# A change to a kernel

A Trainium2 kernel in raw Bass. Each change is traced through the code before it is run; then its result is given, and at the end why.

## The inputs

From the reference program:

~~~python
D_MODEL = 1024
BATCH = 1
SEQ = 512
DEPTH = 2
GRID_W = 64
CTX_LEN = 256
N_Q_HEADS = 8
N_KV_HEADS = 2
GQA_GROUP = N_Q_HEADS // N_KV_HEADS
HEAD_DIM = 128
ATTN_WIDTH = N_Q_HEADS * HEAD_DIM
KV_WIDTH = N_KV_HEADS * HEAD_DIM
ROPE_THETA = 10000.0
ROPE_FREQS = HEAD_DIM // 4
Q_BLOCK = 128
ATTN_SCALE = 1.0 / math.sqrt(HEAD_DIM)
GMLP_WIDTH = D_MODEL
GMLP_GROUPS = 4
GMLP_GROUP_DIM = GMLP_WIDTH // GMLP_GROUPS
CHUNK = 128
CONV_WIDTH = D_MODEL
CONV_KERNEL = 31
CONV_PAD = CONV_KERNEL // 2
N_BRANCHES = 3
D_FF = 4 * D_MODEL
EPS = 1e-6
Q_OFF = 0
K_OFF = Q_OFF + ATTN_WIDTH
V_OFF = K_OFF + KV_WIDTH
GU_OFF = V_OFF + KV_WIDTH
GV_OFF = GU_OFF + GMLP_WIDTH
CG_OFF = GV_OFF + GMLP_WIDTH
GATE_OFF = CG_OFF + 2 * CONV_WIDTH
IN_COLS = GATE_OFF + N_BRANCHES * D_MODEL
DEPTH_2 = 1
HEAD_DIM_2 = 64
GDN_HEADS = 6
GDN_CONV = 4
GDN_CHUNK = 64
GDN_WIDTH = GDN_HEADS * HEAD_DIM_2
NSA_HEADS = 6
NSA_KV_HEADS = 2
NSA_GROUP = NSA_HEADS // NSA_KV_HEADS
CMP_LEN = 32
WINDOW = 512
def setup_inputs(seed=0):
    out = dict(first_inputs(seed))
    for name, value in second_inputs(seed + 1).items():
        if name != "x":
            out[name + "_2"] = value
    return out
def setup_inputs(seed=0):
    import zlib
    import numpy as np
    out = dict(_drawn_inputs(seed))
    spreads = {}
    factors = {'ctx': 4.208,
     'q_norm_g': 8.0,
     'k_norm_g': 8.0,
     'conv_b': 7.147,
     'conv_norm_b': 8.0,
     'norm_mix_2': 5.479,
     'gdn_norm_2': 8.0,
     'nsa_q_norm_2': 8.0,
     'nsa_k_norm_2': 8.0,
     'cmp_pos_2': 6.276,
     'norm_ffn_2': 4.411}
    for name, (base, spread) in spreads.items():
        noise = np.random.default_rng([zlib.crc32(name.encode()), seed]).standard_normal(out[name].shape)
        drawn = base * np.exp(spread * noise) if base else spread * noise
        out[name] = __import__('jax').numpy.asarray(drawn.astype(out[name].dtype))
    for name, factor in factors.items():
        out[name] = (out[name] * factor).astype(out[name].dtype)
    return out
~~~

## The kernel

This version passes the check below. Parts that the changes do not touch are left out, as marked.

~~~python
from contextlib import ExitStack
import numpy as np
import concourse.bass as bass
from concourse import mybir
F32 = mybir.dt.float32
ALU = mybir.AluOpType
ACT = mybir.ActivationFunctionType
AX = mybir.AxisListType
P = 128
DM = 1024
KT = DM // P
TOK, CTX = 512, 256
NALL = TOK + CTX
MT, CT = TOK // P, CTX // P
AT = MT + CT
DEPTH = 2
HEADS, KVH, HD = 8, 2, 128
CONVK = 31
PAD = CONVK // 2
COLS = 512
NVEC = CONVK + 8
GW = (TOK + 2 * PAD) + (CTX + 2 * PAD)
# ... lines 23 to 25 left out
    def __init__(self, sem, per_run, base=0):
        self.sem, self.per_run, self.base = sem, per_run, base
    def at(self, run, n):
        return self.sem, self.base + sum(self.per_run[:run]) + n
class Chain:
    def __init__(self, engine, sem):
        self.engine, self.sem, self.n, self.turn, self.per_turn = engine, sem, 0, 0, 0
    def link(self, instruction):
        instruction.then_inc(self.sem, 1)
        self.n += 1
        self.engine.wait_ge(self.sem, self.n + self.turn)
# ... lines 37 to 39 left out
    def meet(self, back=0):
        self.engine.wait_ge(self.sem, self.n - back + self.turn)
    def enter(self, i, steps):
        self.turn, self.entry, self.steps = i * steps, self.n, steps
    def leave(self, turns):
        assert self.n - self.entry == self.steps, (self.n - self.entry, self.steps)
        self.turn, self.n = 0, self.entry + turns * self.steps
def build_program(nc, t, out):
    ctx = ExitStack()
    with ctx:
# ... lines 50 to 53 left out
        def signal(name, *per_run, after=None):
            if after is not None:
                return Signal(after.sem, per_run, after.base + sum(after.per_run))
            return Signal(semaphore(name), per_run)
        x = sbuf("x", [P, AT, DM])
        ht = sbuf("ht", [P, KT, NALL])
        ring = sbuf("ring", [P, 2, KT, COLS])
        ra = sbuf("ra", [P, KT * NALL])
        rb = sbuf("rb", [P, KT * NALL])
        kvt = sbuf("kvt", [P, AT * COLS + KVH * NALL])
        kv = kvt[:, 0:AT * COLS].rearrange("p (a b) -> p a b", a=AT)
        kt = kvt[:, AT * COLS:].rearrange("p (a b) -> p a b", a=KVH)
        rc = sbuf("rc", [P, KT * NALL + (KT + 1) * GW])
        RD = KT * NALL
        ident = sbuf("ident", [P, P])
        rope = sbuf("rope", [P, MT, HD])
        vec = sbuf("vec", [P, KT, NVEC])
# ... lines 71 to 82 left out
        psum = ctx.enter_context(nc.psum_tensor("psum", [P, 8 * 512], F32))
        mods = nc.dram_tensor("mods", (DEPTH, 2, 6 * DM), F32, kind="Internal").ap()
        def bank(b, n=512, at=0):
            return psum[:, b * 512 + at:b * 512 + at + n]
        q_cm = ra[:, :].rearrange("p (k n) -> p k n", k=KT)
        y_tm = ra[:, :].rearrange("p (t d) -> p t d", t=AT)
        q_tm = rb[:, :].rearrange("p (b t d) -> p b t d", b=2, t=AT)
        acc = rb[:, :].rearrange("p (k n) -> p k n", k=KT)
        xn_b = rb[:, :].rearrange("p (t d) -> p t d", t=AT)
        u_cm = rc[:, 0:RD].rearrange("p (k n) -> p k n", k=KT)
        gv_tm = rc[:, RD:2 * RD].rearrange("p (t d) -> p t d", t=AT)
        PT = rb[:, 0:AT * TOK].rearrange("p (k n) -> p k n", k=AT)
# ... lines 95 to 101 left out
        last_gates = ra[:, 0:4 * NALL].rearrange("p (j n) -> p j n", j=4)
        def gate_of(b, j):
            return last_gates[:, j % 4, :] if b == 2 and j >= 4 else gate4[:, j % 4, :]
        SN, SG, SY, SQ = 0, 6, 12, 24
        def conv_slot(j, start, n):
            return rc[:, bass.ds(RD + j * GW + start, n)]
        NT = [AT, MT]
        LATE0, LATE_B, LATE = 12, 11, 20
        s_const_in = signal("const_in", 16 * 2)
        s_x_in = signal("x_in", 16 * 2)
        s_c_in = signal("c_in", 16 * 2)
        s_vecs_in = signal("vecs_in", *[16 * 8] * DEPTH)
# ... lines 114 to 120 stand in the diff
        s_c_silu = signal("c_silu", 1)
        s_c_turned = signal("c_turned", 1)
        s_c_ready = signal("c_ready", 1)
        s_ada_ps = signal("ada_ps", 4)
        s_ada_sb = signal("ada_sb", 4)
        s_late_in = signal("late_in", 32 * LATE)
# ... lines 127 to 132 left out
        s_cols_ps = signal("cols_ps", 2, 1)
        s_cols_ready = signal("cols_ready", *[1] * (DEPTH + 1))
        s_vec_sb = signal("vec_sb", 1, after=s_ada_sb)
        s_cols2_ready = signal("cols2_ready", 1)
        NORM_T = [AT, AT, AT, MT, MT, MT]
        s_norm_rms = signal("norm_rms", *NORM_T)
        s_norm_xn = signal("norm_xn", *NORM_T)
        s_norm_ps = signal("norm_ps", *NORM_T)
        s_norm_ht = signal("norm_ht", *NORM_T)
        s_norm_hi = signal("norm_hi", *NORM_T)
        s_pre_in = signal("pre_in", *[16 * 2] * DEPTH)
        QT = [AT * 3, MT * 2 + AT]
        s_qkv_ps = signal("qkv_ps", *QT)
        s_qkv_sb = signal("qkv_sb", *QT)
# ... lines 147 to 210 left out
        QKV_LATE = [1, 2, 4, 5, 7, 8, 10, 11, 13, 14, 16, 17]
        def late_at(n):
            w = rc[:, RD:RD + KT * COLS]
            piece = [rc[:, RD + (KT + i) * COLS:RD + (KT + i + 1) * COLS] for i in range(4)]
            return w.rearrange("p (k n) -> p k n", k=KT), piece[0], piece[1][0:2, :], piece[2 + n % 2][0:2, :]
        def late_source(n):
            return (0, n + 4) if n < 8 else (1, n - 8)
        MLP_BLOCKS = ([("up", 0), ("up", 1), ("down", 0)]
                      + [b for e in range(2, 8) for b in (("up", e), ("down", e - 1))] + [("down", 7)])
# ... lines 220 to 225 stand in the diff
            for kind, e in MLP_BLOCKS:
                at[kind, e] = range(seen, seen + (2 if kind == "up" else n // 2))
                seen = at[kind, e].stop
            return at
        def mlp_loaded(run, kind, e):
            b = mlp_first[run] + MLP_BLOCKS.index((kind, e))
# ... lines 232 to 234 left out
        def group(n, e):
            return rc[:, 3072 * (e % 2):3072 * (e % 2) + 4 * n * P].rearrange("p (k n) -> p k n", k=4)
        def group_s(n, e):
            at = kvt[:, 0:3 * n * P] if e == 7 else rc[:, 2 * RD - 1024:2 * RD - 1024 + 3 * n * P]
# ... lines 239 to 241 left out
        W_SUMS = rc[:, RD + 2048:RD + 2048 + 3072]
        def up_s(e):
            return (ra[:, 0:3072] if e == 1 else W_SUMS).rearrange("p (m k n) -> p m k n", m=3, k=4)
        def down_t(e):
            return (W_SUMS if e == 7 else rb[:, 3072:6144]).rearrange("p (m k n) -> p m k n", m=3, k=2)
        def down_block(slot):
            return ring[:, slot, :, :].rearrange("p a b -> p (a b)").rearrange("p (k n) -> p k n", k=4)
        def aside(m, n):
            return rc[:, RD + 512 * m:RD + 512 * m + n]
        def mlp_pe(pe, take, run):
# ... lines 252 to 255 left out
            for kind, e in MLP_BLOCKS:
                slot = take()
# ... lines 258 to 262 left out
                for q, g in enumerate(units_of[kind, e]):
                    a, b, c, d = mlp_set(g)
                    if kind == "up":
                        lo, hi = slice(q * P, q * P + P), slice(256 + q * P, 256 + q * P + P)
                        sums, turned, w, depth, width = up_s(e), tokens_t(n), ring[:, slot, :, :], 4, half
# ... lines 268 to 271 left out
                        b11, b12 = ([ht[:, k, at] for k in range(4)] for at in (ht1, ht2))
                        b21, b22 = ([ht[:, 4 + k, at] for k in range(4)] for at in (ht1, ht2))
                    else:
                        lo, hi = slice(q * P, q * P + P), slice(half + q * P, half + q * P + P)
                        h, w, depth, width = group(n, e), down_block(slot), 2, COLS
# ... lines 277 to 281 left out
                        b11, b12 = ([w[:, k, at:at + COLS] for k in range(2)] for at in (0, COLS))
                        b21, b22 = ([w[:, 2 + k, at:at + COLS] for k in range(2)] for at in (0, COLS))
                    def multiply(to, left, right):
                        for k in range(depth):
                            last = pe.matmul(bank(to, width), left[k], right[k], start=k == 0, stop=k == depth - 1)
# ... lines 287 to 308 left out
        def mlp_act(fn, act, ch, run, add_pair=None, norm_pair=None):
# ... lines 310 to 312 left out
            for kind, e in MLP_BLOCKS:
                for q, g in enumerate(units_of[kind, e]):
                    a, b, c, d = mlp_set(g)
                    width = half if kind == "up" else COLS
# ... lines 317 to 319 left out
                    fn(aside(0, width), bank(c, width)).then_inc(s_pr_cp.sem, 1)
# ... lines 321 to 323 left out
                    fn(aside(1, width), bank(a, width)).then_inc(s_pr_cp.sem, 1)
# ... lines 325 to 339 left out
        def mlp_dve(dve, ch, run, into, early=None, before_last=None, add_pair=None, norm_pair=None):
# ... lines 341 to 344 left out
            def up_sums(e):
                slot, loaded = mlp_loaded(run, "up", e)
# ... lines 347 to 353 left out
            def token_sums():
                t_ = tokens_t(n)
                b11, b12, b21, b22 = ht[:, 0:4, 0:half], ht[:, 0:4, half:2 * half], ht[:, 4:8, 0:half], ht[:, 4:8, half:2 * half]
                dve.wait_ge(*s_norm_ht.at(2 * run + 1, n))
                tt(t_[:, 0, :, :], b12, b11, ALU.subtract).then_inc(s_ht_t.sem, 1)
                dve.wait_ge(*s_norm_hi.at(2 * run + 1, n))
# ... lines 360 to 364 left out
            def down_sums(e):
                slot, loaded = mlp_loaded(run, "down", e)
# ... lines 367 to 471 left out
        PJW = 1822
# ... lines 473 to 697 left out
        def second_act(act, ch, fn, root, norm_root, norm_out):
# ... lines 699 to 716 left out
            for c in range(9):
# ... lines 718 to 721 left out
                if c == 8:
                    act.wait_ge(*s_sm_dve.at(0, 5))
                    fn(ss[:, SQ:SQ + 48], ss[:, SQ:SQ + 48], ACT.Sqrt, bias=eps[:, 0:1]).then_inc(s_sm_act.sem, 1)
# ... lines 725 to 815 left out
            fn(ss[:, SQ + 36:SQ + 60], ss[:, SQ + 36:SQ + 60], ACT.Sqrt, scale=1.0 / D2, bias=eps[:, 0:1]).then_inc(s_sm_act.sem, 1)
# ... lines 817 to 870 left out
        def second_pe(pe, take, turn, norm_turn, product, token_major):
# ... lines 872 to 876 left out
            pe.wait_ge(*s_norm_ht.at(4, MT))
            pe.wait_ge(*s_norm_hi.at(4, MT))
# ... lines 879 to 906 left out
            turn(bank(3, 64), rb[0:64, 2432:2560]).then_inc(s_col2_ps.sem, 1)
            for c in range(9):
                if c % 3 == 0:
                    slot = take()
                if c >= 2:
                    pe.wait_ge(*s_cv_sb.at(0, c - 1))
                product(2 * (c % 2), slot, c % 3, ht, M).then_inc(s_cv_ps.sem, 1)
# ... lines 914 to 1008 left out
            def compress(level, u):
# ... lines 1010 to 1043 left out
                if (level, u) == (3, 7):
                    pe.wait_ge(*s_sm_dve.at(0, 7))
                    turn(bank(7, 32), ckd).then_inc(s_ckt_ps.sem, 1)
# ... lines 1047 to 1193 left out
            pe.wait_ge(*s_wo_in.at(0, 16 * 6))
# ... lines 1195 to 1200 left out
        def second_dve(dve, ch, norm_row, norm_out):
# ... lines 1202 to 1465 left out
            for u in range(NUNITS):
                i, g, br = nsa[u]
                n = (i + 1) * P
                c_ = rstd[:, SQ + 2 * (u % 4):SQ + 2 * (u % 4) + 2]
                dve.wait_ge(*s_ns_e.at(0, u + 1))
                ch.link(dve.reciprocal(c_, ss[:, SQ + 2 * (u % 4):SQ + 2 * (u % 4) + 2]))
# ... lines 1472 to 1479 left out
            for i in range(MT):
                o_, at = by_head(qkv2[:, i, 0:384]), SQ + 36 + 6 * i
# ... lines 1482 to 1491 left out
            for c in range(2):
                for i in range(MT):
                    dve.wait_ge(*s_xw_ps.at(0, 4 * c + i + 1))
                    xs = x[:, i, c * COLS:(c + 1) * COLS]
                    tt(xs, xs, bank(4 + i), ALU.add).then_inc(s_x_mid_part.sem, 1)
                    if c:
                        norm_row(5, i, i, xn_b)
                        if i >= 2:
                            norm_out(5, 1, i - 2)
                if c == 0:
                    up_sums, token_sums, products = mlp_dve(
                        dve, ch, DEPTH, lambda i, c: x[:, i, c * COLS:(c + 1) * COLS])
                    dve.wait_ge(*s_x_mid_part.at(0, MT))
                    up_sums(0)
            norm_out(5, 1, MT - 2)
            norm_out(5, 1, MT - 1)
# ... lines 1508 to 1515 left out
        def _(sp):
            loaded = [0]
            def fetch(src, freed, width=COLS, sixteen=False, four=False):
                slot = loaded[0] % 2
                loaded[0] += 1
                if freed:
                    sp.wait_ge(*freed)
                dst = ring[:, slot, :, 0:width]
                if sixteen:
                    dst = ring[:, slot, :, :].rearrange("p a b -> p (a b)").rearrange("p (t n) -> p t n", t=16)
                if four:
                    dst = down_block(slot)
                sp.dma_start(dst, src).then_inc(wl[slot], 16)
            def mlp(w1, w2, run, freed):
                mlp_first[run] = loaded[0]
                units_of = mlp_units(FN[run])
                for i, (kind, e) in enumerate(MLP_BLOCKS):
                    done = freed[i] if i < 2 else s_pr_ps.at(run, 7 * units_of[MLP_BLOCKS[i - 2]].stop)
                    if kind == "up":
                        fetch(cols(w1, 0)(e), done)
                    else:
                        fetch(w2[e * COLS:(e + 1) * COLS, :].rearrange("(t p) n -> p t n", p=P), done, four=True)
                return [s_pr_ps.at(run, 7 * units_of["down", e].stop) for e in (6, 7)]
            for l in range(DEPTH):
                n = NT[l]
# ... lines 1541 to 1549 stand in the diff
                cgb, cga = cols(w, CG_OFF + DM), cols(w, CG_OFF)
                fetch(q(0), free[0])
                fetch(q(1), free[1])
                fetch(q(2), s_qkv_ps.at(l, n))
                fetch(gu(0), s_qkv_ps.at(l, 2 * n))
                fetch(gu(1), s_qkv_ps.at(l, 2 * n + AT))
                fetch(gv(0), s_gu_ps.at(l, 4))
                fetch(gv(1), s_gu_ps.at(l, 8))
                fetch(cgb(0), s_gv_ps.at(l, n))
                fetch(cgb(1), s_gv_ps.at(l, 2 * n))
                fetch(cga(0), s_cgb_ps.at(l, 4))
                fetch(cga(1), s_cgb_ps.at(l, 8))
                gate_free, out_free = s_cga_ps.at(l, 4), s_cga_ps.at(l, 8)
                for b, (gi, wo) in enumerate(((1, "w_gmlp_o"), (0, "w_attn_o"))):
                    for c in range(2):
                        fetch(cols(w, GATE_OFF + gi * DM)(c), gate_free)
                        fetch(cols(t[wo][l], 0)(c), out_free)
                        gate_free, out_free = s_bg_ps.at(3 * l + b, 4 * c + 4), s_bo_ps.at(3 * l + b, 4 * c + 4)
                fetch(cols(w, GATE_OFF + 2 * DM)(0), gate_free)
                fetch(cols(w, GATE_OFF + 2 * DM)(1), out_free)
                for c in range(2):
                    fetch(cols(t["w_conv_o"][l], 0)(c), s_bg_ps.at(3 * l + 2, 4 * c + 4))
                for c in range(2):
                    fetch(cols(t["w_out"][l], 0)(c), s_bo_ps.at(3 * l + 2, 4 * c + 4))
                after_mlp = mlp(t["w_ff1"][l], t["w_ff2"][l], l, (s_y_ps.at(l, n), s_y_ps.at(l, 2 * n)))
            w = t["w_in_2"][0].rearrange("(t p) n -> p t n", p=P)
            fetch(w[:, :, QKV:QKV + COLS], after_mlp[0])
            for i, freed in enumerate((after_mlp[1], s_pj_ps.at(0, 4), s_cv_ps.at(0, 3))):
                fetch(w[:, :, i * 384:(i + 1) * 384], freed, 384)
            for i, freed in ((1, s_cv_ps.at(0, 6)), (2, s_cv_ps.at(0, 9)), (3, s_pj_ps.at(0, 8))):
                width = min(COLS, PJW - i * COLS)
                fetch(w[:, :, QKV + i * COLS:QKV + i * COLS + width], freed, width)
            for i, freed in enumerate((s_nsa_ss.at(0, 1), s_pj_ps.at(0, 16))):
                fetch(t["cmp_w1_2"][0, i].rearrange("(t d) n -> d t n", d=P), freed, sixteen=True)
            for c in range(2):
                slot, n = loaded[0] % 2, slice(c * COLS, (c + 1) * COLS)
                loaded[0] += 1
                sp.wait_ge(*s_hc_ps.at(0, 1))
                out_rows = t["w_out_2"][0][:, n].rearrange("(t p) n -> p t n", p=P)
                pairs = t["w_out_2"][0][3 * P:6 * P, n].rearrange("(e g d) n -> e d g n", e=2, g=PAIRS)
                for e in range(2):
                    sp.dma_start(ring[D2 * e:D2 * e + D2, slot, 3:6, :], pairs[e]).then_inc(s_wo_in.sem, 16)
                sp.dma_start(ring[:, slot, 0:3, :], out_rows[:, 0:3, :]).then_inc(s_wo_in.sem, 16)
                sp.dma_start(ring[:, slot, 6:8, :], out_rows[:, 6:8, :]).then_inc(wl[slot], 16)
            mlp(t["w_ffn1_2"][0], t["w_ffn2_2"][0], DEPTH, (s_xw_ps.at(0, 4), s_xw_ps.at(0, 8)))
            for q, g in enumerate(mlp_units(MT)["down", 7]):
                sp.wait_ge(*s_pr_out.at(DEPTH, g + 1))
                sp.dma_start(out[:, q:MT:2, :], x[:, q:MT:2, :]).then_inc(s_out_stored.sem, 16)
            sp.wait_ge(*s_out_stored.at(0, 16 * 2))
        @block.gpsimd
        def _(pool):
# ... lines 1601 to 1608 left out
            load(x[:, MT:AT, :], t["ctx"][0].rearrange("(t p) d -> p t d", p=P), s_x_in)
            def late_load(k):
# ... lines 1611 to 1617 left out
                load(bias, t["ada_b"][l:l + 1, block * COLS:(block + 1) * COLS].to_broadcast([2, COLS]), s_late_in)
            def late_store(k):
                l, block = late_source(k)
                pool.wait_ge(*s_late_row.at(0, k + 1))
                load(mods[l, :, block * COLS:(block + 1) * COLS], late_at(k)[2], s_late_out)
# ... lines 1623 to 1629 left out
            for l in range(DEPTH):
# ... lines 1631 to 1633 left out
                load(rc[0:CONVK, 0:DM], t["conv_w"][l], s_vecs_in)
                for r, v in enumerate(("mix_pre_g", "gmlp_norm_g", "conv_b", "conv_norm_g", "conv_norm_b",
                                       "ffn_pre_g")):
                    load(rc[CONVK + r:CONVK + r + 1, 0:DM], t[v][l:l + 1, :], s_vecs_in)
# ... lines 1638 to 1640 left out
                if l == 0:
                    pool.wait_ge(*s_norm_ps.at(0, AT))
# ... lines 1643 to 1675 left out
                pool.wait_ge(*s_norm_ht.at(2 * l + 1, n))
                pool.wait_ge(*s_norm_hi.at(2 * l + 1, n))
                if l == 0:
                    late_columns(1, (0, 1, 3, 4))
                for r, g in enumerate((("mix_pre_g", "ffn_pre_g") if l == 0 else ("norm_mix_2", "norm_ffn_2"))):
                    if l:
                        pool.wait_ge(*s_cols_ready.at(1, 1))
# ... lines 1683 to 1693 left out
        def _(act):
# ... lines 1695 to 1697 left out
            def root(at, n, width, name):
                fn(ss[:, at:at + n], ss[:, at:at + n], ACT.Sqrt, scale=1.0 / width, bias=eps[:, 0:1]).then_inc(name.sem, 1)
# ... lines 1700 to 1702 left out
            def norm_out(run, part, k):
                i = NORM_ORDER[run][k]
                v = i // MT
                act.wait_ge(*s_norm_ps.at(run, k + 1))
                for j in range(4):
                    last = fn(ht[:, j, i * P:(i + 1) * P], bank(2 * (k % 2), P, j * P), ACT.Identity,
                              scale=fused[:, part, j, v:v + 1], bias=modc[:, 2 * part, j, v:v + 1])
                last.then_inc(s_norm_ht.sem, 1)
            def post_root(run, i, k, junk):
                fn(junk, y_tm[:, i, :], ACT.Square, accum_out=ss[:, SY + i:SY + i + 1]).then_inc(s_y_sq.sem, 1)
# ... lines 1713 to 1722 left out
            def attention(l):
# ... lines 1724 to 1739 left out
                for u in range(len(us)):
# ... lines 1741 to 1743 left out
                    if u - 1 in heads:
                        head(heads.index(u - 1))
# ... lines 1746 to 1749 left out
            def conv_squares(l, tiles):
                for j in tiles:
# ... lines 1752 to 1761 left out
            def conv_silu(l):
                for j in range(KT):
                    act.wait_ge(*s_normed.at(l, j + 1))
                    for v, (a, m) in enumerate(streams(l)):
                        last = fn(u_cm[:, j, a:a + m], conv_slot(j, v * (TOK + 2 * PAD), m), ACT.Silu,
                                  scale=vec[:, j, CONVK + 3:CONVK + 4], bias=vec[:, j, CONVK + 4:CONVK + 5])
# ... lines 1768 to 1784 left out
            fn(rb[0:2, 0:DM], rb[0:2, 0:DM], ACT.Silu).then_inc(s_c_silu.sem, 1)
            for l in range(DEPTH):
                n = NT[l]
                if l == 0:
                    act.wait_ge(*s_x_in.at(0, 32))
                    act.wait_ge(*s_consts.at(0, 1))
# ... lines 1791 to 1801 stand in the diff
                            act.wait_ge(*s_qkv_red.at(l, g - 7))
                        fn(ra[:, 512 * (g % 8):512 * (g % 8) + 512], bank(4 + g % 4), ACT.Square).then_inc(s_qkv_sb.sem, 1)
                        if l == 0 and g in QKV_LATE:
                            late_stage(QKV_LATE.index(g))
                        g += 1
                act.wait_ge(*s_qkv_red.at(l, g))
                root(SQ, 4 * 2 * n + 2 * AT, HD, s_qkv_rms)
# ... lines 1809 to 1812 left out
                for g in range(2 * n):
                    c, i = divmod(g, n)
                    act.wait_ge(*s_gv_ps.at(l, g + 1))
                    fn(gv_tm[:, i, c * COLS:(c + 1) * COLS], bank(4 + g % 4), ACT.Gelu_apprx_tanh).then_inc(s_gv_sb.sem, 1)
                act.wait_ge(*s_gv_sb.at(l, 2 * n))
                for i in range(n):
                    ch.link(fn(rc[:, 2 * RD:2 * RD + DM], gv_tm[:, i, :], ACT.Square,
# ... lines 1820 to 1860 left out
                for g in range(2 * n):
                    c, i = divmod(g, n)
                    act.wait_ge(*s_y_ps.at(l, g + 1))
                    fn(y_tm[:, i, c * COLS:(c + 1) * COLS], bank(4 + g % 4)).then_inc(s_y_sb.sem, 1)
                    if c:
                        act.wait_ge(*s_y_sb.at(l, g + 1))
                        post_root(2 * l, i, i, rc[:, RD:RD + DM])
                        act.wait_ge(*s_x_added.at(2 * l, i + 1))
                        norm_root(2 * l + 1, i, i, rc[:, RD:RD + DM])
                        if i == 2 and l == 0:
                            act.wait_ge(*s_cols2_ready.at(0, 1))
                        if i >= 2:
                            norm_out(2 * l + 1, 1, i - 2)
                norm_out(2 * l + 1, 1, n - 2)
                norm_out(2 * l + 1, 1, n - 1)
                def add_pair(q):
                    for k, i in enumerate((q, n // 2 + q)):
                        post_root(2 * l + 1, i, 2 * q + k, rb[:, 3072:3072 + DM])
                def norm_pair(q):
# ... lines 1880 to 1885 stand in the diff
        @block.tensor
        def _(pe):
            def take(ahead=0):
                n = take.blocks
                take.blocks += 1
                pe.wait_ge(wl[n % 2], 16 * (n // 2 + 1 + ahead))
                return n % 2
            take.blocks = 0
            def turn(out_, in_):
                k = in_.shape[0]
                return pe.transpose(out_, in_, ident[0:k, 0:k])
            def product(b, slot, j, rhs, ss_):
                for k in range(KT):
                    for v, (a, m) in enumerate(ss_):
                        last = pe.matmul(bank(b + v, m), ring[:, slot, k, j * P:(j + 1) * P], rhs[:, k, a:a + m],
                                         start=k == 0, stop=k == KT - 1)
                return last
            def channel_major(name, run, used, n, base, rhs, l, before, j0=0, after=None):
                for g in range(j0, j0 + 4 * n):
                    if g % 4 == 0:
                        slot = take()
                    if g - j0 >= 2:
                        pe.wait_ge(*used.at(run, g - 1))
                    elif g == j0:
                        for w in before:
                            pe.wait_ge(*w)
                    product(base + 2 * (g % 2), slot, g % 4, rhs, streams(l)).then_inc(name.sem, 1)
                    if after:
                        after(g)
            def late_part(k):
                w, _, _, _ = late_at(k)
                pe.wait_ge(*s_late_in.at(0, 32 * (k + 1)))
                if k == LATE_B:
                    pe.wait_ge(*s_qkv_sb.at(0, 16))
                if k:
                    pe.wait_ge(*s_late_st.at(0, k))
                ada_block(bank(0 if k < LATE_B else 6), w).then_inc(s_late_ps.sem, 1)
# ... lines 1923 to 1928 left out
            def late(k):
                if k:
                    late_sum(k - 1)
                late_part(k)
            def ada_block(out_, w):
                for half in range(2):
                    for q in range(4):
                        k = 2 * q + half
# ... lines 1937 to 1952 stand in the diff
                        after(g)
            def norm_turn(run, k, rows):
                i = NORM_ORDER[run][k]
                pe.wait_ge(*s_norm_xn.at(run, k + 1))
                if k >= 2:
                    pe.wait_ge(*s_norm_ht.at(run, k - 1))
                    pe.wait_ge(*s_norm_hi.at(run, k - 1))
                for j in range(KT):
                    last = turn(bank(2 * (k % 2) + j // 4, P, (j % 4) * P), rows[:, i, j * P:(j + 1) * P])
                last.then_inc(s_norm_ps.sem, 1)
            def attention(l):
                us = units(l)
                heads = [u for u in range(len(us)) if us[u][4]]
                def scores(u):
                    h, col, _, tiles, _ = us[u]
# ... lines 1968 to 1971 left out
                    if len(tiles) == AT:
# ... lines 1973 to 1979 left out
                def head(u):
                    h, col, _, tiles, _ = us[u]
                    o = heads.index(u)
# ... lines 1983 to 1987 left out
                    for k, kt_ in enumerate(tiles):
                        last = pe.matmul(bank(6 + o % 2, m), kv[:, kt_, v0:v0 + HD], PT[:, k, 0:m],
                                         start=k == 0, stop=k == len(tiles) - 1)
# ... lines 1991 to 1993 left out
                for u in range(len(us)):
# ... lines 1995 to 1999 left out
                    for k in range(len(us[u][3])):
                        last = turn(bank(4, P, k * P), probs[u % 3][:, k * P:(k + 1) * P])
# ... lines 2002 to 2006 left out
            pe.wait_ge(*s_c_silu.at(0, 1))
            for j in range(KT):
                last = turn(bank(4, 2, 2 * j), rb[0:2, j * P:(j + 1) * P])
            last.then_inc(s_c_turned.sem, 1)
            for l in range(DEPTH):
# ... lines 2012 to 2047 stand in the diff
                    pe.wait_ge(*s_late_row.at(0, LATE_B))
                channel_major(s_gu_ps, l, s_gu_sb, 2, 0, ht, l, [s_vec_sb.at(0, 1)] if l else (),
                              after=(lambda j: late(LATE0 + j)) if l == 0 else None)
                if l == 0:
                    late_sum(LATE - 1)
                for c in range(2):
                    before = [s_qkv_sb.at(l, 2 * n + AT)] + ([s_late_row.at(0, LATE)] if l == 0 else [])
                    token_major(s_gv_ps, l, s_gv_sb, c * n, n, ht, () if c else before)
                pe.wait_ge(*s_qkv_roped.at(l, 1))
                pe.wait_ge(*s_gu_sb.at(l, KT))
                for h in range(HEADS + KVH):
                    if h >= 2:
                        pe.wait_ge(*s_qk_cm.at(l, h - 1))
                    for i in range(n if h < HEADS else AT):
                        src = (q_tm[:, h // 4, i, (h % 4) * HD:(h % 4 + 1) * HD] if h < HEADS
                               else kv[:, i, (h - HEADS) * HD:(h - HEADS + 1) * HD])
                        last = turn(bank(2 * (h % 2) + i // 4, P, (i % 4) * P), src)
# ... lines 2065 to 2068 left out
                for g in range(4):
                    last = turn(bank(0, P, g * P), ws_raw[:, g, :])
# ... lines 2071 to 2073 left out
                for j in range(KT):
                    if j >= 2:
                        pe.wait_ge(*s_sv_ready.at(l, j - 1))
                    for i in range(n):
                        last = pe.matmul(bank(2 * (j % 2) + i // 4, P, (i % 4) * P), gv_tm[:, i, j * P:(j + 1) * P],
                                         ws_t[:, j // 2, :], start=True, stop=True)
                    last.then_inc(s_sv_ps.sem, 1)
                channel_major(s_cgb_ps, l, s_cgb_sb, 2, 4, ht, l, [s_att_pt.at(l, UN[l]), s_att_sb.at(l, OH[l])])
                channel_major(s_cga_ps, l, s_glu_ready, 2, 0, ht, l, [s_sv_ready.at(l, KT)])
                for b, rhs in enumerate((u_cm, q_cm, u_cm)):
                    run = 3 * l + b
                    for c in range(2):
                        if b == 2 and c:
                            pass
                        elif b == 2:
# ... lines 2089 to 2092 left out
                            for j in range(KT):
                                if j % 4 == 0:
                                    slot = take()
# ... lines 2096 to 2099 left out
                                product(4 + 2 * (j % 2), slot, j % 4, ht, streams(l)).then_inc(s_bg_ps.sem, 1)
# ... lines 2101 to 2108 left out
                        else:
                            if c:
                                before = [s_bg_sb.at(run, 4)]
                            elif b:
                                before = [s_bg_sb.at(run - 1, KT)]
                            else:
                                before = [s_cgb_sb.at(l, KT)]
                            channel_major(s_bg_ps, run, s_bg_sb, 1, 4, ht, l, before, j0=4 * c)
                        if c:
                            before = [s_bo_sb.at(run, 4)]
                        elif b:
                            before = [s_bo_sb.at(run - 1, KT)]
                        else:
                            before = [s_glu_ready.at(l, KT)]
                        channel_major(s_bo_ps, run, s_bo_sb, 1, 0, rhs, l, before, j0=4 * c)
                token_major(s_y_ps, l, s_y_sb, 0, n, acc, [s_merged.at(3 * l + 2, KT), s_bg_sb.at(3 * l + 2, KT)])
                pe.wait_ge(*s_bo_sb.at(3 * l + 2, KT))
                token_major(s_y_ps, l, s_y_sb, n, n, acc, (),
                            after=lambda g: norm_turn(2 * l + 1, g - n - 2, y_tm) if g >= n + 2 else None)
                for k in (n - 2, n - 1):
                    norm_turn(2 * l + 1, k, y_tm)
                mlp_pe(pe, take, l)
            second_pe(pe, take, turn, norm_turn, product, token_major)
        @block.vector
        def _(dve):
# ... lines 2134 to 2137 left out
            def norm_row(run, i, k, rows):
                dve.wait_ge(*s_norm_rms.at(run, k + 1))
                reciprocal(SN + i, 1)
                ts(rows[:, i, :], x[:, i, :], rstd[:, SN + i:SN + i + 1], None, ALU.mult).then_inc(s_norm_xn.sem, 1)
            def norm_out(run, part, k):
                i = NORM_ORDER[run][k]
                v = i // MT
                dve.wait_ge(*s_norm_ps.at(run, k + 1))
                for j in range(4, KT):
                    last = ts(ht[:, j, i * P:(i + 1) * P], bank(2 * (k % 2) + 1, P, (j - 4) * P),
                              fused[:, part, j, v:v + 1], modc[:, 2 * part, j, v:v + 1], ALU.mult, ALU.add)
                last.then_inc(s_norm_hi.sem, 1)
# ... lines 2150 to 2179 left out
            def normalise_heads(l):
# ... lines 2181 to 2184 left out
                tiles = [(b, i) for b in range(3) for i in range(n if b < 2 else AT)]
                for u, (b, i) in enumerate(tiles):
# ... lines 2187 to 2199 left out
                    xc, xs = ra[:, 4096:4096 + w], ra[:, 4608:4608 + w]
# ... lines 2201 to 2211 left out
            def convolve(l):
                n = TOK if NT[l] == MT else GW - 2 * PAD
                halves = ((0, n // 2), (n // 2, n - n // 2))
                with dve.Fori(0, KT) as j:
                    ch.enter(j, 2 * CONVK - 1)
                    for a, m in halves:
                        ch.note(ts(conv_slot(j, a, m), conv_slot(j + 1, a, m), vec[:, j, 0:1],
                                   vec[:, j, CONVK + 2:CONVK + 3], ALU.mult, ALU.add))
                    for k in range(1, CONVK):
                        for a, m in halves:
                            ch.meet(back=1)
                            step = stt(conv_slot(j, a, m), conv_slot(j + 1, a + k, m), vec[:, j, k:k + 1],
# ... lines 2224 to 2234 left out
            def conv_norm(l):
# ... lines 2236 to 2246 left out
                for j in range(KT):
                    for v, (a, m) in enumerate(streams(l)):
                        slot = conv_slot(j, v * (TOK + 2 * PAD), m)
                        last = tt(slot, slot, conv_slot(KT, v * (TOK + 2 * PAD), m), ALU.subtract)
# ... lines 2251 to 2257 left out
                for j in range(KT):
                    for v, (a, m) in enumerate(streams(l)):
                        slot = conv_slot(j, v * (TOK + 2 * PAD), m)
                        last = tt(slot, slot, kt[:, 1, a:a + m], ALU.mult)
# ... lines 2262 to 2275 left out
                tt(row, bank(1 if k < LATE_B else 7)[0:2, :], bias, ALU.add).then_inc(s_late_row.sem, 1)
            def fuse(part, gain):
                return stt(fused[:, part, :, :], modc[:, 2 * part + 1, :, :], 1.0,
                           gain.to_broadcast([P, KT, 2]), op0=ALU.add, op1=ALU.mult)
            for l in range(DEPTH):
                n = NT[l]
# ... lines 2282 to 2288 stand in the diff
                        ch.note(tt(modc[:, a, :, :], bank(4, 16, 16 * a).rearrange("p (k v) -> p k v", v=2),
                                   vec[:, :, CONVK + 6 + a:CONVK + 7 + a].to_broadcast([P, KT, 2]), ALU.add))
# ... lines 2291 to 2310 stand in the diff
                        if l == 0 and g in QKV_LATE[1:]:
                            late_row(QKV_LATE.index(g) - 1)
                        g += 1
                normalise_heads(l)
                dve.wait_ge(*s_gv_rms.at(l, 1))
                reciprocal(SG, n)
                for i in range(n):
                    last = ts(gv_tm[:, i, :], gv_tm[:, i, :], rstd[:, SG + i:SG + i + 1], None, ALU.mult)
                last.then_inc(s_gv_ready.sem, 1)
                softmax(l)
                for j in range(KT):
                    dve.wait_ge(*s_sv_ps.at(l, j + 1))
                    for v, (a, m) in enumerate(streams(l)):
                        tmp = rb[:, 1536 + 768 * (j % 2) + a:1536 + 768 * (j % 2) + a + m]
                        ch.note(stt(tmp.rearrange("p (c q) -> p c q", q=P),
                                    bank(2 * (j % 2) + v, m).rearrange("p (c q) -> p c q", q=P),
                                    vec[:, j, CONVK + 1:CONVK + 2],
# ... lines 2328 to 2332 left out
                for j in range(KT):
                    dve.wait_ge(*s_cga_ps.at(l, j + 1))
                    dve.wait_ge(*s_cgb_sb.at(l, j + 1))
                    for v, (a, m) in enumerate(streams(l)):
                        slot = conv_slot(j + 1, PAD + v * (TOK + 2 * PAD), m)
                        last = tt(slot, slot, bank(2 * (j % 2) + v, m), ALU.mult)
# ... lines 2339 to 2344 left out
                def next_columns():
                    dve.wait_ge(*s_pre_in.at(l, 32))
                    if l == 0:
                        dve.wait_ge(*s_late_cols.at(1, 16 * 8))
                        ch.note(fuse(1, pre[:, 1, :].unsqueeze(2)))
                        fuse(0, pre[:, 0, :].unsqueeze(2)).then_inc(s_cols_ready.sem, 1)
                    else:
# ... lines 2352 to 2354 left out
                        last.then_inc(s_cols_ready.sem, 1)
                def add_pair(q):
                    two = [rc[:, (1 + k) * DM:(2 + k) * DM] for k in range(2)]
                    dve.wait_ge(*s_pr_out.at(l, UNITS[l] - n // 2 + q + 1))
                    for k, i in enumerate((q, n // 2 + q)):
                        post_scale(i, rb, two[k])
                    for k, i in enumerate((q, n // 2 + q)):
                        post_add(2 * l + 1, i, 2 * q + k, two[k])
# ... lines 2363 to 2368 stand in the diff
                dve.wait_ge(*s_conv_cm.at(l, KT))
                up_sums(0)
                if l == 0:
                    dve.wait_ge(*s_late_cols.at(0, 16 * 4))
                    fuse(1, vec[:, :, CONVK + 5:CONVK + 6]).then_inc(s_cols2_ready.sem, 1)
                    dve.wait_ge(*s_cols2_ready.at(0, 1))
                for i in range(n):
                    dve.wait_ge(*s_y_sb.at(l, n + i + 1))
                    post_scale(i, rc, rc[:, 3 * DM:4 * DM])
                    post_add(2 * l, i, i, rc[:, 3 * DM:4 * DM])
                    norm_row(2 * l + 1, i, i, y_tm)
                    if i >= 2:
                        norm_out(2 * l + 1, 1, i - 2)
                norm_out(2 * l + 1, 1, n - 2)
                norm_out(2 * l + 1, 1, n - 1)
                token_sums()
                products()
            second_dve(dve, ch, norm_row, norm_out)
# ... lines 2387 to 2429 left out
~~~

## The check

Each version is built for the chip and then run in the instruction-level simulator with its race detector on. The run must end, and the outputs must be finite and agree with the reference within bounds. A version can fail by a data race, a semaphore race, a deadlock, NaN or inf, wrong values, a read of memory that it has not written, or a refusal by the build. The simulator fills memory that was never written with NaN and refuses most reads of bytes that still belong to an earlier tile.

## Change 1, to the kernel above

~~~diff
--- before.py
+++ after.py
@@ -114,7 +114,8 @@
         s_gain_in = signal("gain_in", *[32] * DEPTH)
         s_ws_in = signal("ws_in", *[32] * DEPTH)
         s_post_in = signal("post_in", *[48] * (2 * DEPTH))
-        s_wo_in = signal("wo_in", 16 * 6)
+        s_ada_in = [signal(f"ada_in{i}", 16) for i in range(2)]
+        s_wo_in = signal("wo_in", 16 * 6, after=s_ada_in[0])
         s_out_stored = signal("out_stored", 16 * 2, after=s_wo_in)
         wl = [semaphore("w_loaded0"), semaphore("w_loaded1")]
         s_consts = signal("consts", 1)
@@ -220,6 +221,10 @@
         mlp_first = {}
         def pair_order(n):
             return [i for q in range(n // 2) for i in (q, n // 2 + q)]
+        ada_at = [b[:, 2048:6144].rearrange("p (k n) -> p k n", k=KT) for b in (rc, ra)]
+        Q_TILES = [range(AT), (0, 3, 1, 2)]
+        TURNED_FIRST = (6, 4)
+        TURNED_WITH = ({}, {1: (4, 5)})
         NORM_ORDER = [range(AT), range(AT), pair_order(AT), range(MT), pair_order(MT), range(MT)]
         def mlp_units(n):
             at, seen = {}, 0
@@ -1541,9 +1546,11 @@
                 w = t["w_in"][l]
                 if l == 0:
                     ada = cols(t["ada_w"][l], 0)
-                    for i in range(4):
-                        fetch(ada(i), s_ada_ps.at(0, i - 1) if i >= 2 else None)
-                    free = s_ada_ps.at(0, 3), s_ada_ps.at(0, 4)
+                    for i in range(2):
+                        fetch(ada(i), None)
+                    for i in range(2):
+                        sp.dma_start(ada_at[i], ada(2 + i)).then_inc(s_ada_in[i].sem, 16)
+                    free = s_ada_ps.at(0, 1), s_ada_ps.at(0, 2)
                 else:
                     free = after_mlp
                 q, gu, gv = cols(w, 0), cols(w, GU_OFF), cols(w, GV_OFF)
@@ -1791,11 +1798,15 @@
                     for i in range(AT):
                         norm_root(0, i, i, rc[:, 1024:2048])
                 act.wait_ge(*s_cols_ready.at(l, 1))
-                for k in range(NORM_T[2 * l]):
+                for k in range(2 * l, TURNED_FIRST[l]):
                     norm_out(2 * l, 0, k)
+                act.wait_ge(*s_norm_xn.at(2 * l, AT))
                 g = 0
                 for b in range(3):
-                    for i in range(n if b < 2 else AT):
+                    for i in (Q_TILES[l], range(n), range(AT))[b]:
+                        if b == 0:
+                            for k in TURNED_WITH[l].get(g, ()):
+                                norm_out(2 * l, 0, k)
                         act.wait_ge(*s_qkv_ps.at(l, g + 1))
                         fn(q_tm[:, b, i, :] if b < 2 else kv[:, i, :], bank(4 + g % 4))
                         if g >= 8:
@@ -1880,6 +1891,10 @@
                     for k, i in enumerate((q, n // 2 + q)):
                         act.wait_ge(*s_x_added.at(2 * l + 1, 2 * q + k + 1))
                         norm_root(2 * l + 2, i, 2 * q + k, rb[:, 3072:3072 + DM])
+                    if l == 0 and q == 1:
+                        act.wait_ge(*s_cols_ready.at(1, 1))
+                        for k in range(2):
+                            norm_out(2, 0, k)
                 mlp_act(fn, act, ch, l, add_pair, norm_pair)
             act.wait_ge(*s_cols_ready.at(DEPTH, 1))
             second_act(act, ch, fn, root, norm_root, norm_out)
@@ -1937,16 +1952,18 @@
                         last = pe.matmul(out_[32 * q:32 * q + 32, :], ccol[:, k, :], w[:, k, :],
                                          start=half == 0, stop=half == 1)
                 return last
-            def token_major(name, run, used, g0, n, lhs, before, width=COLS, after=None):
+            def token_major(name, run, used, g0, n, lhs, before, width=COLS, after=None, tiles=range(8), ready=None):
                 slot = take()
                 for w in before:
                     pe.wait_ge(*w)
                 for i in range(n):
-                    g = g0 + i
+                    g, at = g0 + i, tiles[i] * P
                     if g >= 4:
                         pe.wait_ge(*used.at(run, g - 3))
+                    if ready:
+                        ready(i)
                     for k in range(KT):
-                        last = pe.matmul(bank(4 + g % 4, width), lhs[:, k, i * P:(i + 1) * P], ring[:, slot, k, 0:width],
+                        last = pe.matmul(bank(4 + g % 4, width), lhs[:, k, at:at + P], ring[:, slot, k, 0:width],
                                          start=k == 0, stop=k == KT - 1)
                     last.then_inc(name.sem, 1)
                     if after:
@@ -2012,36 +2029,56 @@
                 n = NT[l]
                 if l == 0:
                     pe.wait_ge(*s_c_ready.at(0, 1))
-                    for g in range(4):
-                        slot = take()
-                        ada_block(bank(g), ring[:, slot, :, :]).then_inc(s_ada_ps.sem, 1)
-                    for g in range(4):
+                    def columns(g):
                         pe.wait_ge(*s_ada_sb.at(0, g + 1))
                         for c in range(4):
                             last = pe.matmul(bank(4, 2, 2 * (4 * g + c)), ra[:, g * COLS + c * P:g * COLS + (c + 1) * P],
                                              sel[:, :], start=True, stop=True)
-                    last.then_inc(s_cols_ps.sem, 1)
-                    pe.wait_ge(*s_vecs_in.at(0, 16 * 8))
-                    for j in range(KT):
-                        last = turn(bank(5, NVEC, NVEC * j), rc[0:NVEC, j * P:(j + 1) * P])
-                    last.then_inc(s_cols_ps.sem, 1)
-                for k in range(NORM_T[2 * l]):
+                        return last
+                    for g in range(4):
+                        if g < 2:
+                            w = ring[:, take(), :, :]
+                        else:
+                            w = ada_at[g - 2]
+                            columns(g - 2)
+                            if g == 3:
+                                pe.wait_ge(*s_vecs_in.at(0, 16 * 8))
+                                for j in range(KT):
+                                    last = turn(bank(5, NVEC, NVEC * j), rc[0:NVEC, j * P:(j + 1) * P])
+                                last.then_inc(s_cols_ps.sem, 1)
+                                for k in range(2):
+                                    norm_turn(0, k, gv_tm)
+                            pe.wait_ge(*s_ada_in[g - 2].at(0, 16))
+                        ada_block(bank(6 + g % 2), w).then_inc(s_ada_ps.sem, 1)
+                    columns(2)
+                    columns(3).then_inc(s_cols_ps.sem, 1)
+                for k in range(0 if l else 2, TURNED_FIRST[l]):
                     if l and k == 2:
                         pe.wait_ge(*s_pr_out.at(l - 1, UNITS[l - 1]))
                     norm_turn(2 * l, k, y_tm if l else gv_tm)
-                pe.wait_ge(*s_norm_ht.at(2 * l, NORM_T[2 * l]))
-                pe.wait_ge(*s_norm_hi.at(2 * l, NORM_T[2 * l]))
+                def ready(g):
+                    k = NORM_ORDER[2 * l].index(Q_TILES[l][g])
+                    pe.wait_ge(*s_norm_ht.at(2 * l, k + 1))
+                    pe.wait_ge(*s_norm_hi.at(2 * l, k + 1))
+                def turns(g):
+                    for k in TURNED_WITH[l].get(g, ()):
+                        norm_turn(2 * l, k, y_tm if l else gv_tm)
+                def qkv_late(g):
+                    if l == 0 and g in QKV_LATE:
+                        late(QKV_LATE.index(g))
+                def first_after(g):
+                    turns(g)
+                    qkv_late(g)
+                token_major(s_qkv_ps, l, s_qkv_sb, 0, n, ht, [s_cols_ready.at(l, 1)],
+                            after=first_after, tiles=Q_TILES[l], ready=ready)
+                pe.wait_ge(*s_norm_ht.at(2 * l, AT))
+                pe.wait_ge(*s_norm_hi.at(2 * l, AT))
                 if l:
                     pe.wait_ge(*s_vecs_in.at(l, 16 * 8))
                     for j in range(KT):
                         last = turn(bank(3, NVEC, NVEC * j), rc[0:NVEC, j * P:(j + 1) * P])
                     last.then_inc(s_cols_ps.sem, 1)
-                def qkv_late(g):
-                    if l == 0 and g in QKV_LATE:
-                        late(QKV_LATE.index(g))
-                for b in range(2):
-                    token_major(s_qkv_ps, l, s_qkv_sb, b * n, n, ht, [s_cols_ready.at(l, 1)] if b == 0 else (),
-                                after=qkv_late)
+                token_major(s_qkv_ps, l, s_qkv_sb, n, n, ht, (), after=qkv_late)
                 token_major(s_qkv_ps, l, s_qkv_sb, 2 * n, AT, ht, (), after=qkv_late)
                 if l == 0:
                     pe.wait_ge(*s_late_st.at(0, LATE_B))
@@ -2282,7 +2319,9 @@
                 if l == 0:
                     for g in range(4):
                         dve.wait_ge(*s_ada_ps.at(0, g + 1))
-                        dve.tensor_copy(ra[:, g * COLS:(g + 1) * COLS], bank(g)).then_inc(s_ada_sb.sem, 1)
+                        dve.tensor_copy(ra[:, g * COLS:(g + 1) * COLS], bank(6 + g % 2)).then_inc(s_ada_sb.sem, 1)
+                        for i in ((), (0, 1), (2, 3, 4, 5), ())[g]:
+                            norm_row(0, i, i, gv_tm)
                     dve.wait_ge(*s_cols_ps.at(0, 2))
                     ch.link(dve.tensor_copy(vec[:, :, :], bank(5, KT * NVEC).rearrange("p (k r) -> p k r", k=KT)))
                     for a in range(2):
@@ -2291,20 +2330,21 @@
                     ch.meet()
                     fuse(0, vec[:, :, CONVK:CONVK + 1]).then_inc(s_cols_ready.sem, 1)
                     dve.wait_ge(*s_cols_ready.at(0, 1))
-                    for i in range(AT):
-                        norm_row(0, i, i, gv_tm)
-                for k in range(NORM_T[2 * l]):
+                for k in range(2 * l, TURNED_FIRST[l]):
                     norm_out(2 * l, 0, k)
-                if l:
-                    dve.wait_ge(*s_cols_ps.at(1, 1))
-                    dve.tensor_copy(vec[:, :, :], bank(3, KT * NVEC).rearrange("p (k r) -> p k r", k=KT)).then_inc(s_vec_sb.sem, 1)
-                    dve.wait_ge(*s_vec_sb.at(0, 1))
                 g = 0
                 for b in range(3):
-                    for i in range(n if b < 2 else AT):
+                    for i in (Q_TILES[l], range(n), range(AT))[b]:
+                        if b == 0:
+                            for k in TURNED_WITH[l].get(g, ()):
+                                norm_out(2 * l, 0, k)
+                        if l and g == n:
+                            dve.wait_ge(*s_cols_ps.at(1, 1))
+                            dve.tensor_copy(vec[:, :, :], bank(3, KT * NVEC).rearrange("p (k r) -> p k r", k=KT)).then_inc(s_vec_sb.sem, 1)
+                            dve.wait_ge(*s_vec_sb.at(0, 1))
                         dve.wait_ge(*s_qkv_sb.at(l, g + 1))
                         heads = 4 if b < 2 else KVH
-                        at = SQ + 4 * g if b < 2 else SQ + 8 * n + 2 * i
+                        at = SQ + 4 * (b * n + i) if b < 2 else SQ + 8 * n + 2 * i
                         sq = ra[:, 512 * (g % 8):512 * (g % 8) + heads * HD]
                         dve.tensor_reduce(ss[:, at:at + heads], sq.rearrange("p (h d) -> p h d", h=heads),
                                               AX.X, ALU.add).then_inc(s_qkv_red.sem, 1)
@@ -2363,6 +2403,9 @@
                 def norm_pair(q):
                     for k, i in enumerate((q, n // 2 + q)):
                         norm_row(2 * l + 2, i, 2 * q + k, y_tm)
+                    if l == 0 and q == 1:
+                        for k in range(2):
+                            norm_out(2, 0, k)
                 up_sums, token_sums, products = mlp_dve(
                     dve, ch, l, lambda i, c: y_tm[:, i, c * COLS:(c + 1) * COLS], early, next_columns, add_pair, norm_pair)
                 post_rows(2 * l, l, rc)
~~~

### Trace

1. Hunks in order.
 - Signals: two semaphores `ada_in0/1`; `s_wo_in` moves onto `ada_in0` with base 16, `s_out_stored` follows it.
 - Tables: `ada_at` (rc and ra, floats 2048..6143), `Q_TILES`, `TURNED_FIRST`, `TURNED_WITH`.
 - SP: ada blocks 0,1 go to the ring, 2,3 straight to `ada_at`; `free` becomes `s_ada_ps` 1 and 2.
 - ACT: `norm_out` range, new wait on `s_norm_xn`, tile order, layer-1 `norm_out` of k=0,1 moved into layer 0's `norm_pair`.
 - PE: `token_major` gains `tiles` and `ready`; ada, column, vec turns and norm turns interleave; banks 6,7 replace 0..3.
 - DVE: copies from banks 6,7, `norm_row` interleaved, vec copy moved to g==n, reduce index changed, `norm_out` in `norm_pair`.

2. Ring counts. Formerly four ada fetches gave slots 0,1,0,1; now two give 0,1. `fetch(q(0), free[0])` uses slot 0 after `s_ada_ps` 1, and q(1) slot 1 after 2. PE calls `take()` only for g<2, so n=0,1, and q(0) is n=2, threshold `wl[0]` 32. Both sides drop by two and parity is kept. `mlp_first[run] = loaded[0]` follows automatically. Does ada_ps 1 mean block 0 is read? `ada_block(...).then_inc(s_ada_ps.sem, 1)` is on the last matmul, and PE matmuls complete in program order per the Trainium skill's TensorE page. The slot is free.

3. `s_ada_in[0]` then `s_wo_in` base 16. One DMA gives 16; `s_ada_in[0].at(0,16)` waits 16. Later `s_wo_in.at(0, 16*6)` waits 112: 16 + two c times (two pairs + one) = 6 DMAs, 96, total 112. `s_out_stored` base is 16+96=112, ending 144. Could wo increments meet the ada wait? They are issued after the whole of layers 0 and 1, far behind PE's wait for 16. This closes.

4. Buffer `ada_at`: width 4096 = 8×512, matching `cols(...)`'s [P,8,512]. rc[2048:6144] and ra[2048:6144]. Who else uses them then? RD = 8×768 = 6144. gv_tm is rc[6144:12288], disjoint. rc rows 0:39, columns 0:1024 hold the vecs load: disjoint. ACT's `norm_root(0,...)` junk is rc[:,1024:2048]: disjoint. rb[0:2,0:DM] holds c. DVE copies ra[:, g*512:(g+1)*512], g=0..3, that is 0..2047: disjoint from ra 2048. The late pieces use rc from RD up, and appear from QKV_LATE; the printed `late_at` starts at RD, disjoint from 2048..6143.

5. Late-load versus gv_tm: `late_at` w is rc[RD:RD+4096], overlapping gv_tm, which holds normalised rows. The pool waits `s_norm_ps.at(0, AT)` near the first loads (printed at `if l == 0: pool.wait_ge(*s_norm_ps.at(0, AT))`). All six turns still increment s_norm_ps, the last at 6. This holds.

6. ra reuse by Squares: ACT `fn(ra[:, 512*(g%8)...], ..., ACT.Square)` covers ra[0:4096], overlapping the ada columns rows (0..2047) and ada_at[1] (2048..6143). ACT reaches g=0 after `s_qkv_ps` 1, which PE increments after all of ada_block and columns. PE ordering covers both. The DVE writes of ra were waited on by PE through `s_ada_sb` before the columns. This closes. At g=0 does the Square need DVE's ra copies observed? They precede via that chain.

7. PE, l=0. g=0: slot 0, bank 6, ada_ps=1. g=1: slot 1, bank 7, ada_ps=2. g=2: `columns(0)` waits ada_sb 1; so bank 6 is read before ada_block reuses it. g=3: `columns(1)` waits ada_sb 2, bank 7 free. Then vec turns to bank 5, `norm_turn(0,0)` and (0,1) into banks 0..3. After the loop columns(2) waits ada_sb 3, columns(3) ada_sb 4.
 `columns` writes bank 4 columns 2*(4g+c), width 2, `start=True, stop=True` each: each start clears bits of the bank, not data, and no group accumulates. Fine. bank 4 previously held the turned c at `turn(bank(4, 2, 2*j))`, which an earlier reader copies; PE waits `s_c_ready`, which follows.

8. Bank 5's NVEC×8 = 39×8 = 312 floats: fits. `s_cols_ps` for layer 0: total 2, the vec turn first, columns(3) last; DVE waits 2. Same total. Order between the two does not matter.

9. Circular wait check, DVE versus PE. DVE: g=0 waits ada_ps 1, copies, no rows. g=1: waits ada_ps 2, copies, `norm_row` 0 and 1. PE at g=2 needs ada_sb 1; at g=3 needs ada_sb 2, then norm_turn(0,0),(0,1) need norm_xn 1,2: given by DVE at g=1 provided `s_norm_rms` 1,2 come. But between, PE's g=2 ada_block increments ada_ps 3 before g=3. DVE g=2 waits ada_ps 3, copies, rows 2..5. PE g=3: ada_ps 4; columns(2) waits ada_sb 3, columns(3) ada_sb 4. DVE g=3: ada_ps 4, copy bank 7. No circle. `s_norm_rms` comes from ACT, `norm_root` before `s_cols_ready`; ACT waits x_in and consts only, with silu done first. Rows i=2..5 need rms of ctx tiles, which come from `x_in`.
 vecs_in: the pool load into rc[0:39, 0:1024]. Its lead-in lines are left out, and the printed loads show no wait on PE.

10. Bank 6,7 hazard: `late_part` uses bank 6 from k=11, far later. token_major's q products use `bank(4 + g%4)`: g=0 writes bank 4, which DVE reads for modc, and g=1 bank 5. token_major's `before` is `[s_cols_ready.at(l,1)]`, whose increment by `fuse` follows both reads: the vec copy is `ch.link`ed, the modc adds noted and `ch.meet()` taken. g=2, g=3 write banks 6,7: DVE's copies ended at ada_sb 3,4, waited in columns. Closed.

11. PE then `for k in range(2, 6): norm_turn(0,k)`. k=2 waits `norm_ht 1, norm_hi 1`. ACT: waits cols_ready, then norm_out k=0..5. DVE likewise after cols_ready 1. cols_ready needs s_cols_ps 2, which PE has issued. ACT `norm_out` reads bank 0,1: ACT reads bank 2*(k%2), DVE bank +1. Good. After that ACT waits `s_norm_xn.at(0, 6)`, met.

12. l=0 late work: `ready(g)` with Q_TILES[0]=range(6), NORM_ORDER[0]=range(6): waits ht/hi k+1. `late` writes bank 0 (and 1) from g=1, while norm turns have used banks 0..3 and are read by norm_out up to k=5! QKV_LATE first entry 1: `after(1)` runs `late(0)`, whose ada_block writes bank 0. At g=1 only ht/hi ≥ 2 has been waited. Bank 0 was written by norm_turn k=4 and is read by ACT's norm_out k=4, waiting ht 5. Is anything else ordering it? late_part waits `s_late_in.at(0, 32)`: the pool loads late w after `s_norm_ps.at(0, AT)`, which orders after the turns, not after the ACT reads. The first weights load for k=0 takes a DMA, but no wait orders it against norm_ht 5. 
 Sum over known waits: `norm_turn(0,5)` waits ht/hi 4, `ready(1)` waits 2. So PE knows ACT finished norm_out up to k=3 only. norm_out k=4 reads bank 0 (2*(4%2)=0), and `late(0)`'s matmuls write bank 0 unordered by any printed line. The deleted waits `s_norm_ht.at(2*l, NORM_T)` and `s_norm_hi` stood before the first product and were what closed this; the new equivalents stand after the whole first token_major call.

13. Does ACT's own progress order it? `late_stage(0)` follows norm_out, but that is a consumer of late_ps, not a precondition of `late_part(0)`: `if k: pe.wait_ge(*s_late_st...)` skips k=0. Qkv_sb is waited only from g=4. The body of `late_load` is left out, so a further pool wait could exist there; the printed pool wait covers only turns. A similar exposure holds at g=2, where `late_sum(0)`'s target is bank 1 (DVE reads `bank(1 ...)` for late rows), while hi 5 is not waited until g=4's `ready`.

14. Layer 1. PE turns k=0..3 first, k=4,5 after g=1. `ready`: Q_TILES[1]=(0,3,1,2) against pair_order(6)=0,3,1,4,2,5 gives k=0,1,2,4; g=3 waits ht/hi 5, turned at g=1. ACT and DVE take norm_out 4,5 at loop g=1, before waiting for the second product; no circle. y_tm lives in ra, which Squares overwrite: g=0 hits ra[0:512], tile 0, already turned; g=1 onwards follows norm_ps 6. Tile 2 and tile 5 stay intact. `s_norm_xn` 6 orders the row writes too.

15. Layer 1 vec: PE turns into bank 3 after all ht/hi; DVE copies at g==n=4, needing only PE progress. The reduce slot `SQ+4*(b*n+i)` follows the tile number, agreeing with q_tm[:, b, i]. The two norm_outs in `norm_pair(1)` need PE's turns k=0,1 after `mlp_pe`; `norm_pair`'s call sites in `mlp_act` and `mlp_dve` are left out. `add_pair(1)` waits for all but one MLP unit, and those turns do not wait for the last pr_out, so no circle is shown.

16. Weighing: ring counts, shared semaphores, staging buffers and layer 1 close. What remains is layer 0's bank 0 (and bank 1): the late matmuls against ACT's and DVE's norm_out k=4. In time the late weight DMA probably hides it, but the check has a race detector and no printed semaphore orders the pair. The forecast is a data race on PSUM, with some doubt from the omitted pool lines.

Verdict before the run: it fails with a data race (chance of passing: 36 in 100).

### Result

The version failed with a data race.

~~~text
PsumBankConflict: PSUM bank conflict (core 0): PE WRITE(psum) and the earlier Activation READ(psum) both use PSUM bank 0, partitions 0-31, and nothing orders them: the earlier instruction is Activation instruction #33 and engine PE is only synchronized with Activation instructions through #29.
Prior Instruction I-727 : ACT Activation out=[dt.float32@sb_ht_set+2816:[[6144, 128], [1, 128]]] in=[dt.float32@psum_set+384:[[4096, 128], [1, 128]], dt.float32@sb_modc_set+7:[[64, 128], [1, 1]], dt.float32@sb_fused_set+7:[[32, 128], [1, 1]], 0] func=ActivationFunctionType.Identity  update:S[norm_ht]++1
Current Instruction I-3875 :  PE Matmult wait:S[late_in]>=32 out=[dt.float32@psum_set:[[4096, 32], [1, 512]]] in=[dt.float32@sb_rc_set+6144:[[13596, 128], [1, 512]], dt.float32@sb_cstate_set:[[384, 128], [1, 32]]] start_tensor_calc=True stop_tensor_calc=False tile_size=(128, 32) tile_position=(0, 0) 
~~~

## Trying a fix

Step 12 of the trace found this fault. Activation #33 is the `norm_out` of k=4 (tile 4, j=3), reading bank 0; the PE matmul waiting for `late_in` at 32 is `late(0)`. Synchronisation through #29 is k=3. Bank 1 needs `s_norm_hi` at 5 as well.

~~~diff
--- before.py
+++ after.py
@@ -1945,4 +1945,7 @@
                 if k:
                     late_sum(k - 1)
+                else:
+                    pe.wait_ge(*s_norm_ht.at(0, 5))
+                    pe.wait_ge(*s_norm_hi.at(0, 5))
                 late_part(k)
             def ada_block(out_, w):
~~~

The two waits put the k=4 reads of banks 0 and 1 before `late(0)` and the later `late_sum(0)`; k=5 uses banks 2 and 3. All six turns are issued before the first product, and ACT and DVE finish these `norm_out` calls before their loops, so no circle arises. No count changes. The remaining risk is a hidden second fault, chiefly the moved layer-1 `norm_out` calls inside `norm_pair`, whose callers are left out. Chance of passing: 80 in 100.

The patched version passed the check.

The pass confirms that waiting for `s_norm_ht` at 5 before `late(0)` orders the bank 0 pair, so the patch cures the fault; the patched version was not run on a chip. The `s_norm_hi` wait was not tested alone, and that `late_sum(0)` writes bank 1 is likely, from left-out lines. Given up is an overlap: the products at g=2 and g=3 now queue behind the k=4 reads.

## Why change 1 failed

The rule that decides is the one on the Trainium skill's PSUM page: two engines must be kept apart by bank and quadrant, and a collision raises an error and corrupts reads. Before the change, waits on `s_norm_ht` and `s_norm_hi` at `NORM_T[2 * l]` stood before the first product and covered `late` too. On hardware the same pair could collide and give ACT wrong data; the late weight DMA may hide it in time (not run).

The trace in hindsight. Steps 12 and 13 decided it. Step 12 first says "At g=1 only ht/hi ≥ 2 has been waited"; the true value is 4, from `norm_turn(0,5)`, as the step then works out. Two smaller slips changed nothing: step 9 says rows 2..5 need the rms of ctx tiles, but only tiles 4 and 5 are ctx (`x[:, MT:AT, :]`), and step 11 first says ACT's `norm_out` reads "bank 0,1", where, as the step then works out, ACT reads bank 0 or 2 and DVE bank 1 or 3.

The doubt about a hidden pool wait in `late_load` is settled: none ordered the pair. The second exposure, bank 1 against DVE's k=4 reads, rested on the left-out body of `late_sum`, and no message names it; the patched version waits for `s_norm_hi` at 5 before `late(0)`, so it does not have it. The DMA hiding the race in time is a guess, not run.

To carry over. When a full wait before a loop is replaced by a per-tile wait, list every other instruction hooked into that loop, such as `late` here, and check which PSUM banks it reuses and which reader count it relied on the old wait for.
